# A change to a kernel

A Trainium2 kernel in raw Bass. Each change is traced through the code before it is run; then its result is given, and at the end why.

## The inputs

From the reference program:

~~~python
D_MODEL = 1024
BATCH = 1
SEQ = 1024
DEPTH = 2
N_MIXERS = 2
RMS_EPS = 1e-6
ROPE_THETA = 10000.0
Q_BLOCK = 128
MAX_POS_OFFSET = 4096
DA_HEADS = 8
DA_QK_DIM = 64
DA_V_DIM = 2 * DA_QK_DIM
DA_WIDTH = DA_HEADS * DA_V_DIM
MLA_HEADS = 8
MLA_Q_LORA = 384
MLA_KV_LORA = 256
MLA_NOPE = 128
MLA_ROPE = 64
MLA_V = 128
MLA_WIDTH = MLA_HEADS * MLA_V
MLA_IN = MLA_Q_LORA + MLA_KV_LORA + MLA_ROPE + MLA_WIDTH
DEPTH_2 = 1
HEAD_DIM = 64
A_GROUPS = 4
A_WIDTH = A_GROUPS * HEAD_DIM
CHUNK = 128
B_HEADS = 6
B_WIDTH = B_HEADS * HEAD_DIM
DIL_PAIRS = ((128, 1), (512, 4), (2048, 16))
C_HEADS_PER_GROUP = 2
C_GROUPS = len(DIL_PAIRS)
C_HEADS = C_GROUPS * C_HEADS_PER_GROUP
C_WIDTH = C_HEADS * HEAD_DIM
C_DILATIONS = tuple(d for (w, d) in DIL_PAIRS for _ in range(C_HEADS_PER_GROUP))
N_OFFSETS = DIL_PAIRS[0][0] // DIL_PAIRS[0][1] + 1
MIX_WIDTH = A_WIDTH + B_WIDTH + C_WIDTH
IN_WIDTH = 2 * A_WIDTH + 3 * B_WIDTH + 3 * C_WIDTH
D_FF = 2816
CONV_WIDTH = 3
EPS = 1e-6
def setup_inputs(seed=0):
    out = dict(first_inputs(seed))
    for name, value in second_inputs(seed + 1).items():
        if name != "x":
            out[name + "_2"] = value
    return out
def setup_inputs(seed=0):
    import zlib
    import numpy as np
    out = dict(_drawn_inputs(seed))
    spreads = {}
    factors = {'norm_g0': 5.215,
     'lam_q1': 125.824,
     'lam_k1': 64.0,
     'lam_q2': 8.0,
     'lam_k2': 8.0,
     'subln_g': 5.964,
     'ada_b1': 4.129,
     'norm_g1': 8.0,
     'q_a_norm_g': 8.0,
     'kv_a_norm_g': 8.0,
     'g_sgu_2': 5.542,
     'conv_b_2': 4.265,
     'b_sp_2': 2.851}
    for name, (base, spread) in spreads.items():
        noise = np.random.default_rng([zlib.crc32(name.encode()), seed]).standard_normal(out[name].shape)
        drawn = base * np.exp(spread * noise) if base else spread * noise
        out[name] = __import__('jax').numpy.asarray(drawn.astype(out[name].dtype))
    for name, factor in factors.items():
        out[name] = (out[name] * factor).astype(out[name].dtype)
    return out
~~~

## The kernel

This version passes the check below. Parts that the changes do not touch are left out, as marked.

~~~python
import math
from contextlib import ExitStack
import numpy as np
import concourse.bass as bass
from concourse import mybir
F32 = mybir.dt.float32
F32R = mybir.dt.float32r
I32 = mybir.dt.int32
ALU = mybir.AluOpType
ACT = mybir.ActivationFunctionType
AX = mybir.AxisListType
P = 128
S = 1024
D = 1024
NT = D // P
# ... lines 16 to 19 left out
VECTORS = [("c", 8), ("c_2", 8), ("norm_g0", 8), ("norm_g1", 8), ("final_norm_g", 8), ("g_mix_2", 8),
           ("g_ffn_2", 8), ("g_final_2", 8), ("ada_b0", 24), ("ada_b1", 24), ("q_a_norm_g", 3),
           ("kv_a_norm_g", 2), ("subln_g", 1), ("g_sgu_2", 2),
           ("conv_w_2", 132), ("conv_b_2", 44), ("b_ada_2", 48)]
def vector_pieces():
    at, pieces, column = 0, [], {}
    for name, rows in VECTORS:
        column[name] = at
        done = 0
        while done < rows:
            m = min(rows - done, P - at % P)
            pieces.append((name, done, m, at // P, at % P))
            done += m
            at += m
    return pieces, column, at
# ... lines 35 to 43 left out
    before = (127 - c < r).astype(np.float32)
# ... lines 45 to 55 left out
def _build(nc, A, out, consts, ctx):
    def sem(name):
        return ctx.enter_context(nc.semaphore(name))
    def wait(e, s, value):
        if isinstance(value, int) and value <= 0:
# ... lines 61 to 63 left out
    ctx.enter_context(nc.sbuf_tensor("arena", [P, TOTAL], F32))
# ... lines 65 to 98 left out
    raw = [view(raw_at + i * NT * P, NT, P) for i in range(2)]
# ... lines 100 to 109 left out
    pieces, column, nvec = vector_pieces()
# ... lines 111 to 124 left out
    blocks, before, neg_before, causal = (masks[:, i * P:(i + 1) * P] for i in range(4))
    band, pairs = masks[:, 4 * P:6 * P], masks[:, 6 * P:7 * P]
    silu_c = view(take(16), 16)
# ... lines 128 to 132 left out
    raw.append(view(sc_at, NT, P))
    split.append((rounded("w_high2", sc_at + S, NT, P), rounded("w_low2", sc_at + 2 * S, NT, P)))
    class Region:
        def __init__(self, *pieces):
            self.pieces = [list(p) for p in (pieces or (TAIL,))]
        def at(self, n):
            for p in self.pieces:
# ... lines 140 to 143 left out
            assert False, (n, self.pieces)
# ... lines 145 to 150 left out
    def banks(b, n=1):
        return PS[:, b:b + n, :].rearrange("p b c -> p (b c)")
    def col(name, i=0, n=1):
        return VC[:, column[name] + i:column[name] + i + n]
    names = """const_ld vec_ld x_tr x_ev pos_ld vt_tr vt_ev rope lam_ld lam md_acc md_pe
# ... lines 156 to 159 left out
    ada_ld = [in_ld[4 + 2 * u:6 + 2 * u] for u in range(4)]
    gate_ld = in_ld[12:14]
    blk = ctx.enter_context(nc.Block())
    def w_cols(name, first, n):
        return A[name].rearrange("(t p) n -> p t n", p=P)[:, :, bass.ds(first, n)]
# ... lines 165 to 169 left out
    shift_rows, ada_acc = view(sc_at + 2 * S, HALF), view(sc_at + 2 * S + HALF, HALF)
# ... lines 171 to 175 left out
    ADA = [D, 0, D + HALF, HALF]
    ada_at = (h_at, h_at + NT * S, h_at + 4 * S, h_at + NT * S + 4 * S)
    ada = [[x[:, k, :] for k in range(NT)] for x in (view(at, NT, HALF) for at in ada_at)]
    gate_a = view(sc_at + 3 * S, NT, HALF)
    gate_b = [view(sc_at + 7 * S + P, 4, HALF), view(g_at + 7 * S, 2, HALF), view(masks_at + 4 * P, 2, HALF)]
    gates = [[gate_a[:, k, :] for k in range(NT)], [x[:, k, :] for x in gate_b for k in range(x.shape[1])]]
    first_raw = [view(g_at + (1 + i) * S, NT, P) for i in range(2)]
    first_split = [(rounded(f"first_high{i}", g_at + (3 + 2 * i) * S, NT, P),
                    rounded(f"first_low{i}", g_at + (4 + 2 * i) * S, NT, P)) for i in range(2)]
    MODS = [("ada_w0", 0, 24, "ada_b0"), ("ada_w1", 24, 24, "ada_b1"), ("w_ada_2", 48, 48, "b_ada_2")]
    def load_ada(e, u):
        x = view(ada_at[u], NT, HALF)
        w = w_cols("ada_w0", ADA[u], HALF)
        for h in range(2):
            e.dma_start(x[:, 4 * h:4 * h + 4, :], w[:, 4 * h:4 * h + 4, :]).then_inc(ada_ld[u][h], 16)
# ... lines 191 to 195 left out
        for u in range(2):
            load_ada(e, u)
    def load_pieces(e, some):
        for name, first, m, tile, row in some:
# ... lines 200 to 213 stand in the diff
        e.dma_start(gate_a, w_cols("ada_w0", 2 * D, HALF)).then_inc(gate_ld[0], 16)
        w, k = w_cols("ada_w0", 2 * D + HALF, HALF), 0
        for x in gate_b:
# ... lines 217 to 223 stand in the diff
            e.wait_ge(x_ld[t // 2], 16)
            for g in range(2):
                wait(e, s["x_ev"], 2 * t + g - 3)
                for j in range(4):
# ... lines 228 to 230 left out
            if t == 4:
                e.wait_ge(s["vec_ld"], 16 * len(pieces))
# ... lines 233 to 237 left out
        mod_pe(e, 0, 5, ada_acc, 4)
        shift_columns(e, 0)
        e.wait_ge(s["diag0"], 1)
        for h in range(2):
            last = e.matmul(banks(6 + h), ones, diag_r[:, h * HALF:(h + 1) * HALF], start=True, stop=True)
# ... lines 243 to 249 stand in the diff
        for k in range(NT):
            if k % 4 == 0:
                e.wait_ge(ada_ld[2 * u + 1][k // 4], 16)
            r = 64 * (k % 2)
            last = e.matmul(banks(4)[r:r + 1, :], silu_c[:, k:k + 1], ada[2 * u + 1][k], start=(k < 2), stop=(k >= NT - 2))
# ... lines 255 to 261 left out
    def shift_columns(e, u):
        e.wait_ge(s["shift_row"], u + 1)
        if u:
            e.wait_ge(s["md_out"], 3)
        else:
            e.wait_ge(s["x_ev"], 16)
        for j in range(4):
            last = e.matmul(banks(5 * u)[:, j:j + 1], shift_rows[:, j * P:(j + 1) * P], ones[:, 0:1], start=True, stop=True)
        last.then_inc(s["shift_col"], 1)
    def shift_out(e, u):
# ... lines 272 to 293 stand in the diff
        e.memset(one_c, 1.0)
        e.memset(zero_c, 0.0)
        e.drain()
        e.sem_inc(s["md_out"], 1)
        rope_angles(e, 0, posi, ang, tn, tr)
        e.memset(shift_rows, 0.0)
        e.wait_ge(s["silu"], 1)
        e.tensor_scalar(silu_c, silu_c, 1.0, None, ALU.add)
        e.drain()
        e.reciprocal(silu_c, silu_c)
        e.drain()
        e.tensor_tensor(silu_c, silu_c, VC[:, 0:16], ALU.mult)
# ... lines 306 to 311 left out
        e.tensor_reduce(lam_s, lamt.rearrange("p (a b) -> p a b", a=2), AX.X, ALU.add)
# ... lines 313 to 315 left out
        mod_out(e, 0, 8, column["ada_b0"] + 8, 5, 4)
# ... lines 317 to 322 left out
        e.scalar_tensor_tensor(neg_lam, lam_s[:, 1:2], -0.2, lam_s[:, 0:1], ALU.add, ALU.subtract)
        e.tensor_scalar(sub_gain, col("subln_g"), 0.8, None, ALU.mult)
    def vector_scale(e):
        scale_products(e, 1)
        shift_out(e, 0)
        mod_out(e, 1, 12, column["ada_b0"] + 12, 5, 4)
    C1, C2 = 6.28125, float(np.float32(np.round(0.0019353071795864769 * 2**20) / 2**20))
    C3 = 2 * math.pi - C1 - C2
    def rope_angles(e, turn, posi, ang, tn, tr):
# ... lines 332 to 338 left out
        for k, (quarter, table) in enumerate(((0.0, sin_t), (0.25, cos_t))):
            e.tensor_scalar(tn, ang, 1.0 / (2 * math.pi), quarter, ALU.mult, ALU.add)
            e.drain()
            e.tensor_scalar(tn, tn, magic, magic, ALU.add, ALU.subtract)
            e.drain()
            e.scalar_tensor_tensor(tr, tn, -C1, ang, ALU.mult, ALU.add)
            e.drain()
            e.scalar_tensor_tensor(tr, tn, -C2, tr, ALU.mult, ALU.add)
            e.drain()
            e.scalar_tensor_tensor(tr, tn, -C3, tr, ALU.mult, ALU.add)
            e.drain()
            e.tensor_scalar(tr, tr, quarter * 2 * math.pi, 3.1415925, ALU.add, ALU.min)
# ... lines 351 to 364 left out
    def scalar_setup(e):
        exp_and_log(e)
        for t in range(NT):
# ... lines 368 to 374 left out
            if t == 4:
# ... lines 376 to 378 left out
                e.activation(silu_c, VC[:, 0:16], ACT.Exp, scale=-1.0).then_inc(s["silu"], 1)
        e.drain()
        e.wait_ge(s["rope"], 1)
        e.activation(rstd_tok, rstd_tok, ACT.Ln, bias=eps_c, scale=1.0 / D)
# ... lines 383 to 391 left out
    def mod_products(e, m, c_at, ks=range(NT)):
        for k in ks:
            c = silu_c[:, c_at + k:c_at + k + 1]
# ... lines 395 to 398 left out
            else:
                e.drain()
                last = e.scalar_tensor_tensor(macc, stage[:, k, :], c, macc, ALU.mult, ALU.add)
        if ks[-1] == NT - 1:
            last.then_inc(s["md_acc"], 1)
# ... lines 404 to 413 left out
    def split_high(e, src, w, arrived, freed):
        e.wait_ge(*arrived)
# ... lines 416 to 423 left out
    def norm(ready, region, width, tiles, src, dst, gain, shift, sqa, bk):
# ... lines 425 to 435 left out
        def scalar(e, scalar_after=None):
            if sqa is not None:
                e.wait_ge(ss, bs + 1)
                e.activation(region, banks(bk, 2), ACT.Ln, bias=eps_c, scale=1.0 / width)
                e.drain()
# ... lines 441 to 447 stand in the diff
                        e.activation(dst(t), dst(t), ACT.Identity, bias=shift(t)).then_inc(hs, 1)
                    else:
                        e.activation(HH[:, t, :], NB[t % 2], ACT.Identity, bias=shift(t)).then_inc(nh, 1)
        def vector(e, after_tile=None, before_four=None):
            e.wait_ge(rr, b + 1)
            e.drain()
            def low(t):
                e.wait_ge(nh, tiles * bh + t + 1)
                e.scalar_tensor_tensor(HL[:, t, :], NB[t % 2], shift(t), HH[:, t, :].bitcast(F32),
                                       ALU.add, ALU.subtract).then_inc(hs, 1)
# ... lines 458 to 476 left out
    def gain_vector(e, base, scale_at, g):
        e.drain()
        e.scalar_tensor_tensor(gains[:, base:base + 8], mod[:, scale_at:scale_at + 8], 1.0, col(g, 0, 8),
                               ALU.add, ALU.mult)
# ... lines 481 to 491 left out
    class OutProj:
        def __init__(self, weight, row0, kt, gate_at, squares, raw_free, split_free, src_ready, x_back, g2, early=0, early_ready=()):
# ... lines 494 to 497 left out
            self.full, self.fb = slot_full, arrivals(4, 4)
# ... lines 499 to 508 left out
        def raw(self, j):
            return raw[j][:, 0:self.kt, :]
        def sync(self, e, between=None):
            for j in range(2):
# ... lines 513 to 515 left out
                e.dma_start(self.raw(j), self.w[:, :, j * P:(j + 1) * P]).then_inc(self.full[j], 16)
            if between is not None:
                between(e)
            with e.Fori(0, 3) as it:
                for j in range(2):
                    e.wait_ge(s["ws_low"], 2 * it + (self.tile + j + 1))
                    e.dma_start(self.raw(j), self.w[:, :, bass.ds(2 * P * it + (2 + j) * P, P)]).then_inc(self.full[j], 16)
# ... lines 523 to 569 left out
        def high(self, e, n, j, freed=True):
            split_high(e, self.raw(j), self.parts(j), (self.full[j], 8 * n + (self.fb[j] + 16 - 8 * j)),
# ... lines 572 to 582 left out
        def first_low(self, e, j):
            split_low(e, self.raw(j), self.parts(j), self.tile + j)
# ... lines 585 to 598 left out
        def tile_dve(self, e, n, j, more):
            for h in range(2):
                e.wait_ge(self.done, 2 * n + (16 * self.b + h + 1))
                x = sq_of(XT[:, bass.ds(n, 1), h * HALF:(h + 1) * HALF])
                last = e.scalar_tensor_tensor(x, banks(2 * j + h), mod[:, bass.ds(n + self.gate_at, 1)], x,
                                              ALU.mult, ALU.add)
            last.then_inc(self.ev, 1)
            if more:
                split_low(e, self.raw(j), self.parts(j), n + (self.tile + 2))
            if self.squares:
                e.wait_ge(self.sq, n + (8 * self.bs + 1))
                e.tensor_tensor(SQA, SQA, SQ, ALU.add).then_inc(self.squ, 1)
# ... lines 611 to 631 left out
    slot_full = [sem(f"slot_full{i}") for i in range(4)]
# ... lines 633 to 640 left out
    def mod_pe(e, m, bk, acc=None, n=3):
        acc = macc if acc is None else acc
        e.wait_ge(s["md_acc"], m + 1)
        e.wait_ge(s["md_out"], m + 1)
        for j in range(n):
            last = e.matmul(banks(bk)[:, j:j + 1], acc[:, j * P:(j + 1) * P], ones[:, 0:1], start=True, stop=True)
        last.then_inc(s["md_pe"], 1)
    def mod_out(e, m, first, bias, bk, n=3):
        e.wait_ge(s["md_pe"], m + 2)
        e.tensor_tensor(mod[:, bass.ds(first, n)], banks(bk)[:, 0:n],
                        VC[:, bass.ds(bias, n)], ALU.add).then_inc(s["md_out"], 1)
    def diff_attention():
# ... lines 653 to 657 left out
        QN, KN, VR = (R(S) for _ in range(3))
        PT = R(NT, 2 * P)
        V = R(NT, P)
        KP = 3
# ... lines 662 to 664 left out
        full, fb = slot_full, arrivals(15, 15, 1, 1)
        base = new_tiles(4 * HEADS)
        pj, pjA = sem("da_proj_done"), sem("da_proj_read")
# ... lines 668 to 673 left out
        mod_ld, mod_used = in_ld[5], sem("da_mod_used")
        MOD = 7
        QUERIES, LAST = slice(0, 7 * P), slice(7 * P, 8 * P)
        MOD_PARTS = [range(0, 3), range(3, 6), range(6, 8)]
        SCALE = 64 ** -0.5
# ... lines 679 to 686 stand in the diff
            ks = MOD_PARTS[part]
            wait(e, mod_used, 3 * h + part)
            w = A["ada_w1"].rearrange("(t p) n -> p t n", p=P)
# ... lines 690 to 696 stand in the diff
            sync_gates(e)
            keep_x(e, 0, (n0_ready[0], n0_ready[1] + NT))
            for i in range(2):
                e.wait_ge(s["ws_low"], base + i + 1)
                load_tile(e, 1, i)
            e.wait_ge(s["md_acc"], 3)
            load_mod(e, 0, 0)
            with e.Fori(1, HEADS - 1) as it:
                for i in range(4):
                    e.wait_ge(s["ws_low"], 4 * it + (base + i + 1))
                    load_tile(e, it + (i + 2) // 4, (i + 2) % 4)
# ... lines 708 to 712 left out
            for i in range(2):
                e.wait_ge(s["ws_low"], 4 * (HEADS - 1) + base + i + 1)
                load_tile(e, HEADS - 1, i + 2)
# ... lines 716 to 719 left out
        def act_split(e, hh, i):
            split_high(e, raw[i % 2], split[i % 2], (full[i % 2], 32 * hh + (fb[i % 2] + 16 * (i // 2))),
                       (pj, 8 * hh + (2 * i - 2)))
        def dve_split(e, hh, i):
            split_low(e, raw[i % 2], split[i % 2], 4 * hh + (base + i))
        def act_first_split(e, i):
            split_high(e, first_raw[i], first_split[i], (full[2 + i], fb[2 + i] + 16), None)
        def dve_first_split(e, i):
            split_low(e, first_raw[i], first_split[i], base + 2 + i)
        def split_after(q, nxt):
# ... lines 730 to 733 left out
            return None if isinstance(nxt, int) and nxt == HEADS - 1 else (nxt + 1, 0)
        def pe_first(e):
            e.wait_ge(s["ws_low"], base + 2)
            for k in range(NT):
                e.wait_ge(n0_ready[0], n0_ready[1] + k + 1)
                for c in range(4):
                    last = mm3(e, banks(c), split[c // 2], k, H2, slice((c % 2) * HALF, (c % 2 + 1) * HALF),
# ... lines 741 to 755 stand in the diff
            e.wait_ge(pjA, 8 * hh + c)
            for k in range(NT):
                last = mm3(e, banks(PJ), split[c // 2 % 2], k, H2, slice((c % 2) * HALF, (c % 2 + 1) * HALF),
                           k == 0, k == NT - 1)
            last.then_inc(pj, 1)
# ... lines 761 to 808 left out
        def pe_head(e, h, prev, nxt):
            for q in range(8):
# ... lines 811 to 827 left out
                if q == 6:
                    e.wait_ge(ln, 2 * h + 2)
                    mod_pe(e, h + 4, MOD)
        def tensor(e):
            pe_first(e)
            pe_head(e, 0, None, 1)
            with e.Fori(1, HEADS - 1) as it:
                pe_head(e, it, it - 1, it + 1)
            pe_head(e, HEADS - 1, HEADS - 2, None)
            pe_trans(e, HEADS - 1, 7)
# ... lines 838 to 844 stand in the diff
                x = QN if c < Q + 2 else KN
                wait(e, qkr, hh)
                e.activation(x[:, hs], bank(hh, c), ACT.Copy).then_inc(pjA, 1)
                e.drain()
                wait(e, swf, 4 * hh + c - Q)
                for j in range(4):
                    k = j ^ 1
                    last = e.activation(SW[32 * j:32 * j + 32, :], x[32 * k:32 * k + 32, hs], ACT.Copy)
                last.then_inc(swp, 1)
            elif c >= V_AT:
                e.activation(VR[:, hs], bank(hh, c), ACT.Copy).then_inc(pjA, 1)
            else:
                e.activation(sq_of(G[:, bass.ds(hh, 1), hs]), bank(hh, c), ACT.Copy).then_inc(pjA, 1)
        def act_silu(e, hh):
            e.drain()
            z = sq_of(G[:, bass.ds(hh, 1), :])
            e.activation(z, z, ACT.Silu).then_inc(zs, 1)
            exp_and_log(e)
# ... lines 863 to 902 left out
        def act_head(e, h, prev, nxt):
            for q in range(8):
# ... lines 905 to 922 left out
                if nxt is not None:
                    act_chunk(e, nxt, q)
                if q == 1:
                    act_v(e, h)
                    if nxt is not None:
                        act_silu(e, nxt)
                if split_after(q, nxt) is not None:
                    act_split(e, *split_after(q, nxt))
                if q == 6 and nxt is not None:
                    act_query_high(e, nxt, QUERIES)
        def scalar(e):
# ... lines 934 to 948 stand in the diff
            act_head(e, HEADS - 2, HEADS - 3, HEADS - 1)
            act_head(e, HEADS - 1, HEADS - 2, None)
            act_evac(e, HEADS - 1, 7)
            act_o(e, HEADS - 1, 1)
            act_rstd(e, HEADS - 1, 1)
        def first_high(e):
            for i in range(2):
                split_high(e, raw[i], split[i], (full[i], fb[i] + 16), None)
        def first_low(e):
            for i in range(2):
                dve_split(e, 0, i)
        def dve_rope(e, hh, c):
            n = c % 2
            hs = slice(n * HALF, (n + 1) * HALF)
            dst = (QN if c < Q + 2 else KN)[:, hs]
            e.wait_ge(swp, 4 * hh + c - Q + 1)
            e.tensor_tensor(dst, dst, cos_t[:, hs], ALU.mult)
            e.tensor_tensor(SW, SW, sin_t[:, hs], ALU.mult)
            e.drain()
            e.tensor_tensor(dst, dst, SW, ALU.add).then_inc(swf, 1)
# ... lines 969 to 974 left out
        def dve_probs(e, h, q):
# ... lines 976 to 981 left out
            e.scalar_tensor_tensor(E0[q % 2], E1, rinv[:, 2:3], E0[q % 2], ALU.mult, ALU.add).then_inc(pr, 1)
# ... lines 983 to 1010 left out
        def dve_mod(e, h, part):
            for i, k in enumerate(MOD_PARTS[part]):
                c = silu_c[:, k:k + 1]
# ... lines 1014 to 1020 left out
                else:
                    last = e.scalar_tensor_tensor(macc, mod_stage[:, i, :], c, macc, ALU.mult, ALU.add)
            last.then_inc(mod_used, 1)
            if part == 2:
                e.drain()
                e.sem_inc(s["md_acc"], 1)
        def dve_head(e, h, prev, nxt):
            for q in range(8):
# ... lines 1029 to 1035 left out
                if Q < q <= V_AT and nxt is not None:
                    dve_rope(e, nxt, q - 1)
# ... lines 1038 to 1044 left out
                if q == 6:
                    mod_out(e, h + 4, 24 + 3 * h, column["ada_b1"] + 3 * h, MOD)
                if split_after(q, nxt) is not None:
                    dve_split(e, *split_after(q, nxt))
                if q == 6 and nxt is not None:
                    dve_query_low(e, nxt, QUERIES, 0)
                if q == 7:
                    dve_gate(e, h, 0)
        def vector(e):
            e.sem_inc(gt, 1)
# ... lines 1055 to 1069 stand in the diff
            dve_head(e, HEADS - 2, HEADS - 3, HEADS - 1)
            dve_head(e, HEADS - 1, HEADS - 2, None)
            dve_evac(e, HEADS - 1, 7)
            dve_gate(e, HEADS - 1, 1)
        return dict(sync=sync, tensor=tensor, scalar=scalar, vector=vector, pj=pj, gated=(gt, 17),
                    first_high=first_high, first_low=first_low, scored=(sc, 8 * HEADS), probs_read=(tr[1], 9 * HEADS))
    RANKQ, RANKC = 3, 2
# ... lines 1077 to 1086 left out
    def latent_input(slots_free, h_ready):
        full, fb = slot_full, arrivals(7, 7, 0, 0)
        TILES = RANKQ + RANKC + 1 + HEADS
        KP = RANKQ + RANKC
        base = new_tiles(TILES)
        pj, ev, swp = sem("li_proj"), sem("li_out"), sem("li_swapped")
# ... lines 1093 to 1095 left out
        def load(e, i):
            if i == KP:
                e.dma_start(raw[i % 2][:, :, 0:ROPE_W], w_cols("w_in1", KP * P, ROPE_W)).then_inc(full[i % 2], 16)
            else:
                first = i * P if i < KP else (i - 1) * P + ROPE_W
                e.dma_start(raw[i % 2], w_cols("w_in1", first, P)).then_inc(full[i % 2], 16)
# ... lines 1102 to 1105 left out
        def act_split(e, i):
            arrived = (full[i % 2], fb[i % 2] + 16 * (i // 2) + 16)
            freed = slots_free[i] if i < 2 else (pj, i - 1)
            if i != KP:
                split_high(e, raw[i % 2], split[i % 2], arrived, freed)
                return
            e.wait_ge(*arrived)
            e.wait_ge(*freed)
            for j in range(2):
                last = e.activation(split[i % 2][0][:, :, j * ROPE_W:(j + 1) * ROPE_W], raw[i % 2][:, :, 0:ROPE_W], ACT.Copy)
            last.then_inc(s["ws_high"], 1)
        def dve_split(e, i):
            if i != KP:
                split_low(e, raw[i % 2], split[i % 2], base + i)
                return
            e.wait_ge(s["ws_high"], base + i + 1)
            for j in range(2):
                c = slice(j * ROPE_W, (j + 1) * ROPE_W)
                last = e.tensor_tensor(split[i % 2][1][:, :, c], raw[i % 2][:, :, 0:ROPE_W],
                                       split[i % 2][0][:, :, c].bitcast(F32), ALU.subtract)
            last.then_inc(s["ws_low"], 1)
        def first_high(e):
            for i in range(2):
                act_split(e, i)
        def first_low(e):
            for i in range(2):
                dve_split(e, i)
        def tensor(e):
            e.wait_ge(s["ws_low"], base + 2)
            for k in range(NT):
                e.wait_ge(h_ready[0], h_ready[1] + k + 1)
                for i in range(2):
# ... lines 1138 to 1140 left out
                    if k == NT - 1:
                        last.then_inc(pj, 1)
            for i in range(2, TILES):
# ... lines 1144 to 1152 left out
                last.then_inc(pj, 1)
                if i in (KP - 1, KP):
                    acc = li_sqq if i < KP else li_sqc
                    e.wait_ge(squ, RANKQ if i < KP else KP)
                    wait(e, rr, i - KP + 1)
                    for h in range(2):
                        last = e.matmul(banks(6 + h), ones, acc[:, h * HALF:(h + 1) * HALF], start=True, stop=True)
# ... lines 1160 to 1165 left out
        def scalar(e):
            for i in range(TILES):
                e.wait_ge(pj, i + 1)
                if i + 2 < TILES:
                    act_split(e, i + 2)
# ... lines 1171 to 1192 left out
        def vector(e):
# ... lines 1194 to 1196 left out
            for i in range(TILES):
                if i + 2 < TILES:
                    dve_split(e, i + 2)
                if i < KP:
                    acc = li_sqq if i < RANKQ else li_sqc
                    e.wait_ge(ev, i + 1)
                    e.tensor_tensor(acc, acc, li_sq, ALU.add).then_inc(squ, 1)
                    e.drain()
                elif i == KP:
                    bk = 2 * (i % 3)
                    for h in range(2):
# ... lines 1208 to 1212 left out
                        e.tensor_tensor(KPE[:, hs], KPE[:, hs], la_sw, ALU.add).then_inc(kd, 1)
# ... lines 1214 to 1221 left out
        return dict(sync=sync, tensor=tensor, scalar=scalar, vector=vector, pj=(pj, TILES), ready=ready,
# ... lines 1223 to 1232 left out
    def latent_attention(li):
        R = Region((h_at + NT * MCH, 2 * NT * S - NT * MCH), tuple(RT.pieces[0]))
# ... lines 1235 to 1243 left out
        wqn = [X(RANKQ, P) for _ in range(2)]
        wqr = X(RANKQ, 2 * ROPE_W)
        wkv = [X(RANKC, 2 * P) for _ in range(2)]
        wqn_ld, wkv_ld, wqr_ld = in_ld[0:2], in_ld[2:4], in_ld[4]
        pj, qh, low, rlA = sem("la_proj"), sem("la_high"), sem("la_low"), sem("la_v_read")
# ... lines 1249 to 1258 left out
        def load_weights(e, n):
            cols = w_cols("w_q_b", (P + ROPE_W) * n.h, P)
            e.dma_start(wqn[n.odd], cols).then_inc(wqn_ld[n.odd], 16)
            e.dma_start(wkv[n.odd], w_cols("w_kv_b", n.h * 2 * P, 2 * P)).then_inc(wkv_ld[n.odd], 16)
            if not n.odd:
                for j in range(2):
                    e.dma_start(wqr[:, :, j * ROPE_W:(j + 1) * ROPE_W],
                                w_cols("w_q_b", (P + ROPE_W) * n.h + ((P + ROPE_W) * j + P), ROPE_W)).then_inc(wqr_ld, 16)
        def load_mod(e, m):
            e.dma_start(stage, w_cols("w_ada_2", MCH * m, MCH)).then_inc(in_ld[9], 16)
        def sync(e):
            e.wait_ge(s["ws_low"], li["lows"])
            e.wait_ge(*li["pj"])
            load_weights(e, Head(0, 0, 0))
            e.wait_ge(s["md_acc"], 12)
            load_mod(e, 0)
            def head(t):
                e.wait_ge(pj, t.sets)
                load_weights(e, t.next())
                for n in range(2):
                    e.wait_ge(s["md_acc"], 2 * t.h + 13 + n)
# ... lines 1280 to 1284 left out
            e.wait_ge(s["md_acc"], 27)
            load_mod(e, 15)
        def pe_set(e, t, name, init=False):
# ... lines 1288 to 1305 left out
            if x == 0:
                if name[0] == "R":
                    e.wait_ge(wqr_ld, 32 * n.half + 48)
                elif name[0] == "Q":
# ... lines 1310 to 1324 left out
            last.then_inc(pj, 1)
        def pe_mod(e, t, j, more):
# ... lines 1327 to 1333 left out
            mod_pe(e, 2 * t.h + (12 + j), SET)
        def pe_scores(e, t, q):
            if q == 0:
                e.wait_ge(low, t.lows)
            if not (q < 2 and isinstance(t.h, int) and t.h == 0):
# ... lines 1339 to 1401 left out
        def set_index(t, name, init):
            if init:
                return list(INIT).index(name)
            return {"V0": 0, "V1": 1, "R0": 2, "R1": 3, "Q0": 2 + t.turn, "Q1": 3 + t.turn, "K0": 4 + t.turn,
                    "K1": 5 + t.turn}[name]
        def act_set(e, t, name, init=False):
# ... lines 1408 to 1411 left out
            e.wait_ge(pj, (0 if init else t.sets) + (set_index(t, name, init) + 1))
# ... lines 1413 to 1421 left out
            else:
                dst = (QNH if name[0] == "Q" else KNH)[n.odd]
# ... lines 1424 to 1463 left out
        def dve_set(e, t, name, init=False):
# ... lines 1465 to 1472 left out
            if name[0] == "R":
# ... lines 1474 to 1476 left out
                e.tensor_tensor(QPE[:, hs], QPE[:, hs], SW, ALU.add).then_inc(low, 1)
            else:
                hi, lo = ((QNH, QNL) if name[0] == "Q" else (KNH, KNL))
                e.tensor_tensor(lo[n.odd][:, hs], src, hi[n.odd][:, hs].bitcast(F32), ALU.subtract).then_inc(low, 1)
        def dve_rope(e, odd, count):
            own, other = slice(64 * odd, 64 * odd + 64), slice(64 - 64 * odd, 128 - 64 * odd)
            e.wait_ge(qs, count)
            e.tensor_tensor(QPS[odd][other, :], QPE[own, :], QPS[odd][own, :].bitcast(F32), ALU.subtract)
# ... lines 1485 to 1498 left out
        def dve_mod_out(e, t, j):
            mod_out(e, 2 * t.h + (12 + j), 48 + 6 * t.h + 3 * j, column["b_ada_2"] + 6 * t.h + 3 * j, SET)
        def dve_head(e, t, prev, more=True):
            for q in range(8):
# ... lines 1503 to 1515 left out
                if q == 1 and more and not t.odd:
                    dve_rope(e, 1, 2 * t.half + 2)
                if q == 3 and more and t.odd:
                    dve_rope(e, 0, 2 * t.half + 3)
# ... lines 1520 to 1523 left out
        def vector(e):
            e.sem_inc(gt, 1)
            t0 = Head(0, 0, 0)
            for name in INIT:
                dve_set(e, t0, name, True)
                if name == "R1":
                    e.drain()
                    dve_rope(e, 0, 1)
# ... lines 1532 to 1539 left out
        return dict(sync=sync, tensor=tensor, scalar=scalar, vector=vector, pj=(pj, 56), gated=(gt, 17))
    def squares(ready):
# ... lines 1542 to 1547 left out
        def add(e, n):
# ... lines 1549 to 1552 left out
            e.tensor_tensor(SQA, SQA, SQ, ALU.add).then_inc(used, 1)
        return dict(scalar=scalar, add=add, used=used)
    A_W = 256
    B_AT, C_AT, QKV = 2 * A_W, 2 * A_W + 3 * 384, 384
    def spatial_gating(slots_free, h_ready):
# ... lines 1558 to 1560 left out
        full, fb = slot_full, arrivals(2, 2)
        base = new_tiles(4)
        ld = in_ld[6]
        pj, act, ss, rr, vn, wm = (sem("sg_" + n) for n in ("proj", "act", "sumsq", "rstd", "v_normed", "w_masked"))
        trw, trv, tev, mix, fin = (sem("sg_" + n) for n in ("trw", "trv", "tr_out", "mixed", "done"))
        C = [A_W, A_W + P, 0, P]
        def load(e, i):
            wait(e, s["ws_low"], base + i - 1)
            e.dma_start(raw[i % 2], w_cols("w_in_2", C[i], P)).then_inc(full[i % 2], 16)
# ... lines 1570 to 1581 left out
        def tensor(e):
            e.wait_ge(s["ws_low"], base + 2)
            for k in range(NT):
                e.wait_ge(h_ready[0], h_ready[1] + k + 1)
                for i in range(2):
# ... lines 1587 to 1589 left out
                    if k == NT - 1:
                        last.then_inc(pj, 1)
            for i in range(2, 4):
# ... lines 1593 to 1597 left out
                last.then_inc(pj, 1)
# ... lines 1599 to 1625 left out
        def high(e, i):
            split_high(e, raw[i % 2], split[i % 2], (full[i % 2], fb[i % 2] + 16 * (i // 2) + 16),
                       (pj, i - 1) if i >= 2 else slots_free)
# ... lines 1629 to 1631 left out
        def first_low(e):
            for i in range(2):
                split_low(e, raw[i], split[i], base + i)
        def scalar(e):
            e.wait_ge(s["x_kept"], 32)
            for i in range(4):
                e.wait_ge(pj, i + 1)
# ... lines 1639 to 1659 left out
        def vector(e):
            for i in range(2, 4):
                split_low(e, raw[i % 2], split[i % 2], base + i)
# ... lines 1663 to 1674 left out
            for i in range(2):
                e.wait_ge(mix, i + 1)
                e.tensor_tensor(BSP[:, i, :], BSP[:, i, :], banks(2 * i, 2), ALU.add)
                e.drain()
                e.tensor_tensor(G[:, i, :], BSP[:, i, :], UG[:, i, :], ALU.mult).then_inc(fin, 1)
        return dict(sync=sync, tensor=tensor, scalar=scalar, vector=vector, pj=pj, fin=fin,
# ... lines 1681 to 1685 left out
    mixing_rest = [tuple(p) for p in MX.pieces]
    IDR, BANDR, PAIRSR = (rounded(name, masks_at + at * P, n * P)
                          for name, at, n in (("ident_rounded", 8, 1), ("band_rounded", 9, 2), ("pairs_rounded", 11, 1)))
    PJ = 4
# ... lines 1690 to 1694 left out
    def mix_sync(e):
        for p in range(6):
            for i in range(3):
# ... lines 1698 to 1700 left out
                e.dma_start(raw[i], w_cols("w_in_2", mix_columns(p, i), P)).then_inc(mp_full[i], 16)
    def mix_split_high(e, p, i, first=None):
        split_high(e, raw[i], split[i], (mp_full[i], mp_fb[i] + 16 * p + 16),
                   first if p == 0 else (mp_pj, 6 * p + 2 * i - 4))
    def mix_split_low(e, p, i):
        split_low(e, raw[i], split[i], mp_base + 3 * p + i)
    def mix_chunk(e, p, c, parts=(0, 1)):
# ... lines 1708 to 1711 left out
        for k in range(parts[0] * NT // 2, (parts[-1] + 1) * NT // 2):
            last = mm3(e, banks(PJ), split[c // 2], k, H2, slice((c % 2) * HALF, (c % 2 + 1) * HALF),
# ... lines 1714 to 1721 left out
    def mix_read(e, p, c):
# ... lines 1723 to 1731 left out
        elif c < 4:
            wait(e, mp_roped, 4 * (p - 3) + c)
            e.activation(RAWC, banks(PJ), ACT.Copy).then_inc(mp_read, 1)
# ... lines 1735 to 1738 left out
        else:
            e.activation(dilated(VR, p - 3, n), natural(banks(PJ), p - 3), ACT.Copy).then_inc(mp_read, 1)
    def mix_rope(e, p, c):
# ... lines 1742 to 1748 left out
        e.tensor_tensor(dst, dst, natural(SWC, t), ALU.add).then_inc(mp_roped, 1)
    def stick_breaking(prev):
# ... lines 1751 to 1756 left out
        sc, st, be, wt = (sem("sb_" + n) for n in ("scores", "stay", "beta", "weights"))
# ... lines 1758 to 1850 left out
        def scalar(e):
            for i in range(3):
                mix_split_high(e, 0, i, (prev["pj"], 4))
# ... lines 1854 to 1913 left out
    def dilated_windows(prev, gating, early_parts):
        R = Region(*mixing_rest)
        E = [R(2, HALF) for _ in range(2)]
        LS = R(3, S)
        PT = [R(2, 4, P) for _ in range(2)]
# ... lines 1919 to 2125 left out
        def dve_two_sum(e):
            e.wait_ge(new, 2)
            e.tensor_tensor(Z, LS[:, 0, :], LS[:, 1, :], ALU.add)
            for n in range(2):
                e.tensor_tensor(G[:, 5 + n, :], G[:, 5 + n, :], LS[:, n, :], ALU.mult)
        def dve_three(e, h):
# ... lines 2132 to 2142 left out
            e.tensor_tensor(z, z, m2, ALU.add).then_inc(old, 1)
# ... lines 2144 to 2186 left out
    def feed_forward(j0, count, last_low, split_free, h_ready, g_free):
# ... lines 2188 to 2192 left out
        full, fb = slot_full, arrivals(count, count)
        base = new_tiles(2 * count)
        pj, rd, cv, cu, sl, pd, hi, wr = ff_sems
        BK = 4
        def sync(e):
            for i in range(2):
                e.wait_ge(s["ws_low"], last_low + i)
                e.dma_start(raw[i], w_cols("w_up_2", i * D_FF + j0 * P, P)).then_inc(full[i], 16)
            with e.Fori(0, count - 1) as it:
                for i in range(2):
                    e.wait_ge(s["ws_low"], 2 * it + (base + i + 1))
                    e.dma_start(raw[i], w_cols("w_up_2", it * P + (i * D_FF + (j0 + 1) * P), P)).then_inc(full[i], 16)
        def pe_first(e):
            e.wait_ge(s["ws_low"], base + 2)
            e.wait_ge(rd, 2)
            for k in range(NT):
                e.wait_ge(h_ready[0], h_ready[1] + k + 1)
                for i in range(2):
# ... lines 2211 to 2213 left out
                    if k == NT - 1:
                        last.then_inc(pj, 1)
        def pe_tile(e, it, i):
# ... lines 2217 to 2222 left out
            last.then_inc(pj, 1)
# ... lines 2224 to 2229 left out
        def tap(w, i, it):
            return VC[:, bass.ds(it + (column["conv_w_2"] + w * 2 * FT + i * FT + j0), 1)]
        def act_tile(e, it, down):
            for i in range(2):
                e.wait_ge(pj, 2 * it + (2 * j0 + i + 1))
                e.wait_ge(cu, 2 * it + (2 * j0 + i + 1))
                e.activation(U[i][:, 2:S + 2], banks(BK + 2 * i, 2), ACT.Copy)
                e.activation(AC[i], banks(BK + 2 * i, 2), ACT.Identity, scale=tap(2, i, it),
                             bias=VC[:, bass.ds(it + (column["conv_b_2"] + i * FT + j0), 1)]).then_inc(rd, 1)
                if down is None:
                    split_high(e, raw[i], split[i], (full[i], 16 * it + (fb[i] + 32)), None)
# ... lines 2241 to 2246 left out
        def first_high(e):
            if j0 == 0:
                e.sem_inc(rd, 2)
            for i in range(2):
                split_high(e, raw[i], split[i], (full[i], fb[i] + 16), split_free[i])
        def first_low(e):
            for i in range(2):
                split_low(e, raw[i], split[i], base + i)
# ... lines 2255 to 2259 left out
        def dve_tile(e, it, down):
            for i in range(2):
                e.wait_ge(rd, 2 * it + (2 * j0 + i + 3))
                e.scalar_tensor_tensor(AC[i], U[i][:, 1:S + 1], tap(1, i, it), AC[i], ALU.mult, ALU.add)
                e.drain()
                last = e.scalar_tensor_tensor(AC[i], U[i][:, 0:S], tap(0, i, it), AC[i], ALU.mult, ALU.add)
                if i == 0:
                    last.then_inc(cv, 1)
                if down is None:
                    split_low(e, raw[i], split[i], 2 * it + (base + 2 + i))
# ... lines 2270 to 2291 left out
        return dict(first_high=first_high, first_low=first_low, sync=sync, tensor=tensor, scalar=scalar, vector=vector, pj=pj, written=(wr, j0 + count))
# ... lines 2293 to 2324 left out
    norm0 = norm(None, banks(6, 2), D, NT, xt, None, gain_col, shift_col(0), None, 6)
    n0_ready = norm0["ready"]
    diff = diff_attention()
    out0 = OutProj("w_out0", 0, NT, 16, True, [], [(diff["pj"], 64)], [diff["gated"]], 0, H2)
    norm1 = norm(out0.squared, RR, D, NT, xt, None, gain_col, shift_col(24), SQA, 0)
    latent_in = latent_input([out0.slot_done(i) for i in range(2)], norm1["ready"])
    latent = latent_attention(latent_in)
    out1 = OutProj("w_out1", 0, NT, 24 + 16, True, [latent["gated"]], [latent["pj"], latent["gated"]],
                   [latent["gated"]], None, H2)
    norm2 = norm(out1.squared, RR, D, NT, xt, xt, lambda t: col("final_norm_g", t), None, SQA, 0)
    squares2 = squares(norm2["ready"])
    norm3 = norm((squares2["used"], NT), RR, D, NT, xt, None, gain_col, shift_col(48), SQA, 0)
    gating = spatial_gating(out1.finished, norm3["ready"])
    mp_base = new_tiles(18)
    mp_full, mp_fb = slot_full, arrivals(6, 6, 6)
# ... lines 2340 to 2345 left out
    norm4 = norm(out2.squared, RR, D, NT, xt, None, lambda t: gains[:, 8 + t:9 + t], shift_col(72), SQA, 0)
    ffn, prev, started, j0 = [], out2, norm4["ready"], 0
    for count in GROUPS:
        up = feed_forward(j0, count, prev.tile + 7, [prev.slot_done(i) for i in range(2)], started, prev.finished)
        down = OutProj("w_down_2", j0 * P, count, 88, j0 + count == FT, [], [(up["pj"], 2 * (j0 + count))],
# ... lines 2351 to 2353 left out
    norm5 = norm(down.squared, RR, D, NT, xt, xt, lambda t: col("g_final_2", t), None, SQA, 0)
    result = output(norm5["ready"])
    @blk.sync
    def _(e):
        sync_setup(e)
        diff["sync"](e)
        out0.sync(e, lambda e: fetch_x(e, 0, [diff["scored"], diff["probs_read"]]))
        latent_in["sync"](e)
        latent["sync"](e)
        out1.sync(e)
        gating["first_sync"](e)
        e.dma_start(masks, consts[:, P + 2:]).then_inc(s["mask_ld"], 16)
        e.dma_start(posi2, A["positions_2"].to_broadcast([P, S])).then_inc(s["pos_ld"], 16)
        keep_x(e, 1, (norm2["ready"][0], norm2["ready"][1] + NT))
        gating["sync"](e)
        mix_sync(e)
        out2.sync(e, lambda e: fetch_x(e, 1, [windows["free"]]))
        for up, down in ffn:
            up["sync"](e)
            down.sync(e)
        result["sync"](e)
    @blk.scalar
    def _(e):
        scalar_loads(e)
        scalar_setup(e)
        diff["first_high"](e)
        scalar_tables(e)
        norm0["scalar"](e, lambda e: shift_rows_scalar(e, 1))
        diff["scalar"](e)
        out0.scalar(e)
        latent_in["first_high"](e)
        norm1["scalar"](e)
        latent_in["scalar"](e)
        latent["scalar"](e)
        out1.scalar(e)
        norm2["scalar"](e)
        squares2["scalar"](e)
        gating["first_high"](e)
        norm3["scalar"](e)
        gating["scalar"](e)
        stick["scalar"](e)
        windows["scalar"](e)
        out2.scalar(e)
        ffn[0][0]["first_high"](e)
        norm4["scalar"](e)
        for i, (up, down) in enumerate(ffn):
            if i:
                up["first_high"](e)
            up["scalar"](e, down)
            down.scalar(e)
        exp_and_log(e)
        norm5["scalar"](e)
        result["scalar"](e)
    @blk.vector
    def _(e):
        vector_setup(e)
        diff["first_low"](e)
        vector_scale(e)
        gain_vector(e, 0, 8, "norm_g0")
        norm0["vector"](e, None, lambda e: shift_out(e, 1))
        diff["vector"](e)
        out0.vector(e)
        gain_vector(e, 0, 32, "norm_g1")
        latent_in["first_low"](e)
        norm1["vector"](e)
        latent_in["vector"](e)
        latent["vector"](e)
        out1.vector(e)
        norm2["vector"](e, squares2["add"])
        gain_vector(e, 0, 56, "g_mix_2")
        gain_vector(e, 8, 80, "g_ffn_2")
        e.tensor_scalar(mod[:, 64:72], mod[:, 64:72], 1.0, None, ALU.add)
        e.tensor_scalar(mod[:, 88:96], mod[:, 88:96], 1.0, None, ALU.add)
        gating["first_low"](e)
        norm3["vector"](e)
        gating["vector"](e)
        stick["vector"](e)
        windows["vector"](e)
        out2.vector(e)
        e.drain()
        ffn[0][0]["first_low"](e)
        norm4["vector"](e)
        for i, (up, down) in enumerate(ffn):
            if i:
                up["first_low"](e)
            up["vector"](e, down)
# ... lines 2440 to 2445 stand in the diff
        tensor_setup(e)
        diff["tensor"](e)
        out0.tensor(e)
        norm1["tensor"](e)
        latent_in["tensor"](e)
        latent["tensor"](e)
        out1.tensor(e)
        norm2["tensor"](e)
        norm3["tensor"](e)
        gating["tensor"](e)
        stick["tensor"](e)
        windows["tensor"](e)
        out2.tensor(e)
        norm4["tensor"](e)
        for up, down in ffn:
            up["tensor"](e)
            down.tensor(e)
        norm5["tensor"](e)
        result["tensor"](e)
_INS = ["x", "c", "positions", "ada_w0", "ada_b0", "norm_g0", "w_in0", "lam_q1", "lam_k1", "lam_q2", "lam_k2",
# ... lines 2466 to 2468 left out
def kernel(**inputs):
# ... lines 2470 to 2489 left out
    out = nc.dram_tensor("out_0", (1, S, D), F32, kind="ExternalOutput").ap()
# ... lines 2491 to 2493 left out
~~~

## The check

Each version is built for the chip and then run in the instruction-level simulator with its race detector on. The run must end, and the outputs must be finite and agree with the reference within bounds. A version can fail by a data race, a semaphore race, a deadlock, NaN or inf, wrong values, a read of memory that it has not written, or a refusal by the build. The simulator fills memory that was never written with NaN and refuses most reads of bytes that still belong to an earlier tile. The race detector takes semaphore waits and drains, with what follows from them, as order. Queue order serves between TensorE's matmuls and transposes, except in the row-tile case below; on another engine it does not order a compute instruction's write after an earlier compute instruction's read, whatever the distance. It also counts as data races, when nothing orders them, two engines on one PSUM bank and 32-partition quadrant, reads included; two matmuls from different row tiles of one tiling mode into one bank and quadrant; and two Pool instructions in which different Q7 cores both read or both write the same 16 partitions, the cores being counted from each operand's start partition. A wait on an engine's compute instruction covers its earlier compute instructions. Most reads of SBUF or PSUM bytes last written under another tensor's name are refused, padding included.

## Change 1, to the kernel above

~~~diff
--- before.py
+++ after.py
@@ -200,14 +200,13 @@
             v = A[name].rearrange("(r q) -> r q", q=P)
             e.dma_start(rows[row:row + m, tile * P:(tile + 1) * P], v[first:first + m, :]).then_inc(s["vec_ld"], 16)
     def sync_small(e):
-        load_pieces(e, pieces[10:])
         for i, n in enumerate(("lam_q1", "lam_k1", "lam_q2", "lam_k2")):
             e.dma_start(lamr[:, 64 * i:64 * i + 64],
                         A[n].rearrange("(a n) -> a n", a=1).to_broadcast([P, 64])).then_inc(s["lam_ld"], 16)
     def sync_gates(e):
         e.wait_ge(s["rstd0"], 1)
         for i in range(2):
-            e.dma_start(first_raw[i], w_cols("w_in0", (1 + i) * D, P)).then_inc(slot_full[2 + i], 16)
+            e.dma_start(first_raw[i], w_cols("w_in0", (3 - i) * D, P)).then_inc(slot_full[2 + i], 16)
         e.wait_ge(s["rope"], 1)
         e.wait_ge(s["vt_tr"], 1)
         e.wait_ge(s["lam"], 1)
@@ -217,7 +216,7 @@
             e.dma_start(x, w[:, k:k + x.shape[1], :]).then_inc(gate_ld[1], 16)
             k += x.shape[1]
     def scalar_loads(e):
-        load_pieces(e, pieces[:10])
+        load_pieces(e, pieces)
     def tensor_setup(e):
         e.wait_ge(s["const_ld"], 16)
         for t in range(NT):
@@ -243,7 +242,6 @@
         last.then_inc(norm_sems[1], 1)
         mod_pe(e, 1, 5, ada_acc, 4)
         shift_products(e, 1)
-        shift_columns(e, 1)
     def shift_products(e, u):
         e.wait_ge(s["silu"], 2)
         wait(e, s["shift_row"], u)
@@ -272,22 +270,25 @@
         e.wait_ge(s["shift_col"], u + 1)
         e.tensor_tensor(mod[:, 4 * u:4 * u + 4], banks(5 * u)[:, 0:4],
                         col("ada_b0", 4 * u, 4), ALU.add)
-    def ada_products(e, m, x, arrived):
+    def ada_products(e, m, x, acc, arrived):
         for k in range(NT):
             c = silu_c[:, k:k + 1]
             if k in arrived:
                 e.wait_ge(*arrived[k])
             if k == 0:
                 e.wait_ge(s["md_pe"], m + 1)
-                last = e.tensor_scalar(ada_acc, x[k], c, None, ALU.mult)
+                last = e.tensor_scalar(acc, x[k], c, None, ALU.mult)
             else:
                 e.drain()
-                last = e.scalar_tensor_tensor(ada_acc, x[k], c, ada_acc, ALU.mult, ALU.add)
+                last = e.scalar_tensor_tensor(acc, x[k], c, acc, ALU.mult, ALU.add)
         last.then_inc(s["md_acc"], 1)
     def scale_products(e, i):
-        ada_products(e, i, ada[2 * i], {4 * h: (ada_ld[2 * i][h], 16) for h in range(2)})
-    def gate_products(e, i):
-        ada_products(e, 2 + i, gates[i], {0: (gate_ld[i], 48 if i else 16)})
+        ada_products(e, i, ada[2 * i], ada_acc, {4 * h: (ada_ld[2 * i][h], 16) for h in range(2)})
+    def gpsimd_gates(e):
+        e.wait_ge(s["md_acc"], 2)
+        e.wait_ge(n0_ready[0], n0_ready[1] + NT)
+        for i in range(2):
+            ada_products(e, 2 + i, gates[i], gates[i][0], {0: (gate_ld[i], 48 if i else 16)})
     def vector_setup(e):
         e.memset(ones, 1.0)
         e.memset(eps_c, EPS)
@@ -441,7 +442,7 @@
                 e.activation(region, region, ACT.Exp, scale=-0.5).then_inc(rr, 1)
             if shift is not None:
                 for t in range(tiles):
-                    if scalar_after is not None and t == 3:
+                    if scalar_after is not None and t == 1:
                         scalar_after(e)
                     e.wait_ge(hn, tiles * bn + t + 1)
                     if dst is not None:
@@ -679,8 +680,11 @@
         PJ = 4
         COLUMNS = [3 * D // P, 0, D // P, 2 * D // P]
         Q, V_AT = 2, 6
+        FIRST_ORDER = [Q, Q + 1, Q + 2, Q + 3, 0, 1, V_AT, V_AT + 1]
+        def place(hh, c):
+            return FIRST_ORDER.index(c) if isinstance(hh, int) and hh == 0 else c
         def bank(hh, c):
-            return banks(c if isinstance(hh, int) and hh == 0 else PJ)
+            return banks(place(hh, c) if isinstance(hh, int) and hh == 0 else PJ)
         def load_tile(e, hh, i):
             e.dma_start(raw[i % 2], w_cols("w_in0", (hh + COLUMNS[i]) * P, P)).then_inc(full[i % 2], 16)
         def load_mod(e, h, part):
@@ -690,7 +694,7 @@
             e.dma_start(mod_stage[:, 0:len(ks), :], w[:, ks[0]:ks[-1] + 1, bass.ds(MCH * h, MCH)]).then_inc(mod_ld, 16)
         def sync(e):
             for i in range(2):
-                load_tile(e, 0, i)
+                e.dma_start(raw[i], w_cols("w_in0", COLUMNS[1 + i] * P, P)).then_inc(full[i], 16)
             for u in (2, 3):
                 load_ada(e, u)
             sync_small(e)
@@ -741,15 +745,17 @@
                                k == 0, k == NT - 1)
                     if k == NT - 1:
                         last.then_inc(pj, 1)
+                if k == 1:
+                    shift_columns(e, 1)
             for c in range(4, 8):
                 e.wait_ge(s["ws_low"], base + c // 2 + 1)
                 for k in range(NT):
                     last = mm3(e, banks(c), first_split[c // 2 - 2], k, H2, slice((c % 2) * HALF, (c % 2 + 1) * HALF),
                                k == 0, k == NT - 1)
                 last.then_inc(pj, 1)
-                if c in (4, 6):
+                if c > 5:
                     e.wait_ge(pjA, 1)
-                    mod_pe(e, c // 2, 0, ada_acc, 4)
+                    mod_pe(e, c - 4, 0, gates[c - 6][0], 4)
         def pe_chunk(e, hh, c):
             if c % 2 == 0:
                 e.wait_ge(s["ws_low"], 4 * hh + (base + c // 2 + 1))
@@ -838,7 +844,7 @@
             pe_pv(e, HEADS - 1, 3)
             pe_sumsq(e, HEADS - 1, 1)
         def act_chunk(e, hh, c):
-            e.wait_ge(pj, 8 * hh + c + 1)
+            e.wait_ge(pj, 8 * hh + place(hh, c) + 1)
             n = c % 2
             hs = slice(n * HALF, (n + 1) * HALF)
             if Q <= c < V_AT:
@@ -934,15 +940,16 @@
             e.sem_inc(ln, 1)
             for i in range(2):
                 act_first_split(e, i)
-            for c in range(8):
+            for c in range(Q, V_AT):
                 act_chunk(e, 0, c)
-                if c == 5:
-                    act_split(e, 1, 0)
-            act_silu(e, 0)
             e.wait_ge(s["x_kept"], 16)
             act_query_high(e, 0, QUERIES)
             act_key_high(e, 0)
             act_key_copy(e, 0)
+            for c in (0, 1, V_AT, V_AT + 1):
+                act_chunk(e, 0, c)
+            act_split(e, 1, 0)
+            act_silu(e, 0)
             act_head(e, 0, None, 1)
             with e.Fori(1, HEADS - 2) as it:
                 act_head(e, it, it - 1, it + 1)
@@ -1055,15 +1062,14 @@
             for i in range(2):
                 dve_first_split(e, i)
             rope_sign_of_sin(e, 0)
-            for i in range(2):
-                gate_products(e, i)
-                for c in range(Q + 2 * i, Q + 2 * i + 2):
-                    dve_rope(e, 0, c)
-                mod_out(e, 2 + i, 16 + 4 * i, column["ada_b0"] + 16 + 4 * i, 0, 4)
-            dve_split(e, 1, 0)
+            for c in range(Q, V_AT):
+                dve_rope(e, 0, c)
             e.wait_ge(s["x_kept"], 16)
             dve_query_low(e, 0, QUERIES, 0)
+            for i in range(2):
+                mod_out(e, 2 + i, 16 + 4 * i, column["ada_b0"] + 16 + 4 * i, 0, 4)
             dve_key_low(e, 0)
+            dve_split(e, 1, 0)
             dve_head(e, 0, None, 1)
             with e.Fori(1, HEADS - 2) as it:
                 dve_head(e, it, it - 1, it + 1)
@@ -2440,6 +2446,9 @@
             down.vector(e)
         norm5["vector"](e)
         result["vector"](e)
+    @blk.gpsimd
+    def _(e):
+        gpsimd_gates(e)
     @blk.tensor
     def _(e):
         e.sem_inc(s["md_pe"], 1)
~~~

### Trace

1. Hunks in order.
- `sync_small`/`scalar_loads`: all vector pieces go on the ACT queue (`rows`, `vec_ld`).
- `sync_gates`: `first_raw[0]`, `first_raw[1]` get column blocks 3D, 2D (`slot_full[2..3]`).
- `tensor_setup`: `shift_columns(e, 1)` leaves (bank 5, `shift_row`, `shift_col`).
- `ada_products`: takes `acc`; gates move to `gpsimd_gates`, with acc `gates[i][0]`.
- norm: `scalar_after` at t == 1, not 3.
- `FIRST_ORDER`, `place`, `bank`: head 0 bank map. `sync` loads `COLUMNS[1 + i]` into `raw[i]`.
- `pe_first`: `shift_columns` after k == 1; `mod_pe` for m = 2, 3 after c = 6, 7, into bank 0.
- `act_chunk` waits by place; ACT `scalar` and DVE `vector` of head 0 reordered; Pool block added.

2. Vector pieces. Is a count lost? `load_pieces(e, pieces)` issues every piece once, each adding 16 to `vec_ld`, and PE waits `16 * len(pieces)`, the full total. Same rows, same destination, earlier issue. Closed.

3. Weights against chunks. `COLUMNS` is [24, 0, 8, 16] blocks: z, q, k, v. Now `raw[0]`=q, `raw[1]`=k, `first_raw[0]` at 3D = z, `first_raw[1]` at 2D = v. PE writes q to banks 0,1, k to 2,3, z to 4,5, v to 6,7. `place` gives chunk 2→0, 3→1, 4→2, 5→3, 0→4, 1→5, 6→6, 7→7. `act_chunk` waits pj 1,2,3,4 for chunks 2..5, then 5,6,7,8 for 0,1,6,7. Banks and counts agree. Arrivals stay one per slot semaphore.

4. For head 1, `pe_chunk(1, 0)` waits `pjA` >= 8; head 0 gives eight increments in any order. `act_split(e, 1, 0)` waits pj 6; `split[0]` now serves banks 0,1 (pj 1,2), so it is free. Its place as fifth `ws_high` increment, after two `first_high` and two `act_first_split`, is kept on both ACT and DVE. Closed.

5. Can `shift_columns(e, 1)` inside k == 1 deadlock? PE needs `n0_ready` + 2, then `shift_row` >= 2 and `md_out` >= 3. ACT runs `shift_rows_scalar` before tile 1; its PE source, `shift_products(e, 1)`, was issued in setup. DVE blocks at `shift_out(e, 1)` before tile 4, needing `shift_col` 2. The `NB[t % 2]` pair means tile 3 can be formed only after `low(1)`, so `hs` has reached 2 by then. PE passes k = 1 and DVE is released. At k == 2 this argument would not hold; at k == 1 it does. The DVE loop itself is left out, but two slots force this lag. The ACT move from t = 3 to t = 1 is needed, since `n0_ready` 2 must not hang on it and the row must exist early.

6. Banks around it. Bank 4's shift rows are read by ACT before `shift_row` 2, which PE waits on, so c = 4 may write bank 4. Bank 5's columns are read by DVE in `shift_out` before tile 4; c = 5 comes after `n0_ready` + 8. `md_out` 3 covers the earlier `mod_out(1)` read of bank 5. The open groups in banks 0..3 are untouched by a start in bank 5.

7. Semaphore `md_acc`: DVE makes 1 and 2, Pool waits 2 and makes 3 and 4. Could a DVE increment from `dve_mod` of head 0 take the place of 4? DVE reaches it only after `mod_out(e, 3, ...)`, which waits `md_pe` 5, made by `mod_pe(3)`, which waits `md_acc` 4. No race.

8. `md_pe`: 1 at start, then 2, 3 from m = 0, 1. Pool i = 0 waits 3; `mod_pe(2)` waits `md_acc` 3 and `md_out` 3 and makes 4; Pool i = 1 waits 4. `mod_pe(3)` waits `md_out` 4, from DVE `mod_out(2)`, placed after four ropes and `dve_query_low`. Those need ACT chunks 2..5 (pj 1..4) and `act_query_high`, with `x_kept` from sync after `n0_ready` + 8. None needs PE past c = 7. ACT's chunk 7 wants pj 8, incremented before `mod_pe(3)`. No cycle.

9. Bank 0: `e.wait_ge(pjA, 1)` must now mean that bank 0 was read. The first ACT chunk is 2, whose bank is `banks(0)`. Right. Does a head 0 score write bank 0 before DVE reads the last gate columns? `dve_key_low` stands after both `mod_out` calls, and scores need the low parts; a wait on it covers the earlier reads.

10. New exposure: ACT makes queries and keys high before reading banks 4..7. Could head 0's PE work overwrite those or read VR early? Printed facts: `PJ = 4` is guarded by `pjA` 8, and `MOD = 7` is used at q == 6 after `ln`. Two maps of 128 x 1024 scores take four banks, plausibly 0..3, read by chunks 2..5. The score and transpose lines are left out. In the steady loop the query high part at q == 6 precedes `act_chunk(nxt, 7)`, so VR's second half already arrives after it there, which suggests PE's V work has a wait of its own. Not proven by print.

11. Pool operands: SBUF fp32, scalar pointer `silu_c` [P,1], no PSUM, all from partition 0, so each Q7 core keeps its 16 partitions. The Trainium skill's GPSIMD page warns that consecutive Pool instructions are no barrier between cores; here cores agree, and `e.drain()` separates each accumulate. `silu_c` was written on DVE before `md_acc` 2. At k = 0 the output equals `x[0]` exactly, elementwise in place, and no later `x[k]` aliases it.

12. Does a longer life of the gate buffers collide? Sync loads `mod_stage` after `md_acc` 3, but PE still reads `gates[0][0]`, now at sc_at+3S. Where is `mod_stage`? Its line is left out. It is 3*384 = 1152 = S+P words; `gate_a` ends at sc_at+7S and `gate_b` starts at 7S+P, which fits a stage at 6S..7S+P, over k = 6, 7 of `gate_a` only, both read before `md_acc` 3. Region order QN, KN, VR, PT, V also fits: PT at 3S, V at 5S. PT is first filled from head 0's probabilities, after PE has passed `mod_pe(3)`. `gates[1][0]` at 7S+P would meet buffers of head 0, likewise behind PE. VR over `shift_rows` and `ada_acc` is written after pj 7, 8, past their last PE reads.

13. Could `act_key_high` or `act_key_copy` write gate bytes while Pool works? They wait for `x_kept`, which points at the freed XT space; the destinations are left out. This stays a moderate doubt.

14. Weighing. Chunk mapping and counts close on printed lines; bank 0 reuse and the deadlock candidates also lean on left-out ones. The riskiest new access is PE reading `gates[0][0]` beside the `mod_stage` DMA; the sizes place the stage away from it, and `md_acc` 3 covers the part it does overlap. Next is reuse of banks 5..7 in head 0 on unseen lines. If anything fails it would be a data race there. The forecast is a pass.

Verdict before the run: it passes the check (chance of passing: 77 in 100).

### Result

The version was refused by the build.

~~~text
ValueError: I-7254: Engine Pool is invalid for TensorScalarPtr instruction. Must be DVE. A scalar_tensor_tensor runs only on the Vector engine (DVE), and the compiler refuses the program. Use nc.vector.scalar_tensor_tensor
  line 2449, in _build: @blk.gpsimd
  line 2451, in _: gpsimd_gates(e)
  line 291, in gpsimd_gates: ada_products(e, 2 + i, gates[i], gates[i][0], {0: (gate_ld[i], 48 if i else 16)})
  line 283, in ada_products: last = e.scalar_tensor_tensor(acc, x[k], c, acc, ALU.mult, ALU.add)
~~~

## Trying a fix

The build refuses a `scalar_tensor_tensor` on Pool, an instruction that only the Vector engine runs. The new Pool block calls `gpsimd_gates`, which hands its engine to `ada_products`. There k = 0 issues `tensor_scalar`; k = 1 then reaches the `scalar_tensor_tensor` that the message quotes, written for DVE and shared by both callers. Moving the gates to Pool set the fault off; trace step 11 weighed operands and cores, not the opcode. A repair has to supply multiply and add as two Pool instructions, ordered, with room for the product. Each `x[k]` is dead after its use, so the product can replace it in place. Branching inside `ada_products` mends both gate calls and leaves the DVE scale products fused; no other compute call is printed on Pool.

~~~diff
--- before.py
+++ after.py
@@ -279,7 +279,11 @@
                 e.wait_ge(s["md_pe"], m + 1)
                 last = e.tensor_scalar(acc, x[k], c, None, ALU.mult)
-            else:
+            elif acc is ada_acc:
                 e.drain()
                 last = e.scalar_tensor_tensor(acc, x[k], c, acc, ALU.mult, ALU.add)
+            else:
+                e.tensor_scalar(x[k], x[k], c, None, ALU.mult)
+                e.drain()
+                last = e.tensor_tensor(acc, acc, x[k], ALU.add)
         last.then_inc(s["md_acc"], 1)
     def scale_products(e, i):
~~~

Pool now issues only `tensor_scalar`, which the build had accepted at k = 0, and `tensor_tensor`. The drain orders both the product and the previous sum before each add, and the last add still carries `md_acc`. The in-place writes follow the `gate_ld` waits and precede `md_acc` 3 or 4, so `mod_stage` and later users stay behind them. Counts and space do not change. The main risk is a race in left-out head 0 lines that the refusal hid; a pass is likelier. Chance of passing: 71 in 100.

The patched version passed the check.

The pass confirms that Pool may issue `tensor_scalar` and `tensor_tensor` here and shows no second fault; the patched version was not run on a chip. The patch cures the fault and gives up only the fused multiply-add for the gates. The forecast that "`mod_stage` and later users stay behind them" is too wide: `load_mod(e, 0, 0)` waits for `md_acc` 3, and the second gate's writes come after that. The line that places `mod_stage` is left out, so only the pass speaks for the two being apart. Nor did a repair have to use two Pool instructions: the message names the Vector engine as the other way, which would take back the move of the gates.

## Why change 1 failed

The rule that decides the case comes from the build's message: an engine may issue only the instructions that the build allows it, and a fused `scalar_tensor_tensor` belongs to the Vector engine. Before the change the helper was reached only through `scale_products` and `gate_products`, both called in Vector code, and that alone kept its line legal.

On a chip. The build refuses this version, so no program exists and nothing reaches a chip.

The trace in hindsight. Step 11 went wrong. It opens "Pool operands: SBUF fp32, scalar pointer `silu_c` [P,1], no PSUM", then tests partitions, drains and aliasing. It never asked whether the instruction itself may run on Pool. The printed code shows a helper once called only in Vector code now receiving another engine, with `scalar_tensor_tensor` inside. Every other printed use of that instruction whose caller is shown is in Vector code, which was a reason to doubt it.

Step 12 rests on an inferred address. It sets the stage away from `gates[0][0]` although the line for `mod_stage` is left out, and step 14 called this the riskiest access. The patched version keeps the sum in `gates[0][0]` and passed, so no race was reported there.

Step 14 also went wrong in saying that any failure would be a data race on the unseen lines, and in forecasting a pass: the failure was a refusal by the build on a printed line.

Step 5 gives a false reason for the move of `scalar_after`. At t == 1 ACT runs it before tile 1, so `n0_ready` 2 does hang on it, while at t == 3 it did not. This closes no cycle, since the PE source of the row was issued in setup.

Steps 3, 4 and 7 hold against the printed lines, while step 9 also leans on the left-out score lines. None of them bears on a refusal by the build.

To carry over. When a change hands a helper written for one engine to another, check each instruction in it for whether that engine may issue it, before checking operands and order; `scalar_tensor_tensor` is refused on Pool by the build.
